# Transformer block with conv and pooling mixer and slot-packed mixture of experts

A Trainium2 kernel in Tile, and a series of changes to it. Each change is traced through the code, then its result is given.

The kernel normalises 512 tokens, mixes them through a gated convolution and pooling stage, and routes each token to two of 32 experts. Token entries are packed into slots of 128 rows; for each slot `gather` fetches rows of `h1d` by index, `gate_up`, `act`, `atr` and `down` run the experts, and weights stream in through `pump`. Results of the slots before `CMB` go through the DRAM tile `yd`, from which `fetch` gathers rows per token and `collect` adds them to `tok`; later slots are added by one-hot matmuls in `scatter` or by the selectors of the last slots. Entries over an expert's capacity are handled in `overflow` under a runtime `tc.If`. Tiles that share a tag take turns in its slots, and tracked reads and writes of each tile, `yd` and `h1d` included, order the engines and DMAs.

## The inputs

The reference program's inputs, by name, type and shape:

~~~text
x: float32 [1, 512, 1024]
p: float32 [1, 1, 512, 256]
ln_in_g: float32 [1024]
ln_in_b: float32 [1024]
w_in: float32 [1, 1024, 2048]
conv_w: float32 [1, 3, 512]
conv_b: float32 [1, 512]
pool_w: float32 [1, 4, 128, 128]
pool_scale: float32 [1, 512]
w_out: float32 [1, 1024, 1024]
ln1_g: float32 [1, 1024]
ln1_b: float32 [1, 1024]
w_rg: float32 [1, 1024, 4]
b_rg: float32 [1, 4]
w_re: float32 [1, 4, 1024, 8]
b_re: float32 [1, 4, 8]
w_gate: float32 [1, 4, 8, 1024, 256]
w_up: float32 [1, 4, 8, 1024, 256]
w_down: float32 [1, 4, 8, 256, 1024]
w_pg: float32 [1, 1024, 1024]
b_pg: float32 [1, 1024]
w_ple: float32 [1, 256, 1024]
ln2_g: float32 [1, 1024]
ln2_b: float32 [1, 1024]
~~~

## The kernel

This version passes the check below. Parts that the changes do not touch are left out, as marked.

~~~python
import numpy as np
from contextlib import ExitStack
import concourse.bass as bass
import concourse.tile as tile
from concourse import mybir
from concourse.bass import ds
from concourse._compat import with_exitstack
F32 = mybir.dt.float32
F32R = mybir.dt.float32r
BF16 = mybir.dt.bfloat16
F16 = mybir.dt.float16
U32 = mybir.dt.uint32
I32 = mybir.dt.int32
AF = mybir.ActivationFunctionType
OP = mybir.AluOpType
AX = mybir.AxisListType
PSUM = bass.MemoryType.PSUM
DRAM = bass.MemoryType.DRAM
P = 128
T = 512
NC = T // P
D = 1024
KD = D // P
E = 32
EPG = 8
NG = 4
F = 256
CK = 3
WINDOWS = (2, 4, 8, 16)
ALPHA = 2.0 ** 0.25
EPS = 1e-5
NST = 4
SEQ = 'qhpqhpqpppp'
_Q = [tuple((18 + 4 * i + j, 32) for j in range(4)) for i in range(3)]
_H = [((4, 96), (30, 32)), ((5, 96), (31, 32))]
_P = [((6 + 2 * i, 64), (7 + 2 * i, 64)) for i in range(6)]
ORDER_S = [((0, 64), (1, 64)), ((2, 64), (3, 64))] + [{"q": _Q, "h": _H, "p": _P}[k].pop(0) for k in SEQ]
# ... lines 38 to 54 left out
NS = len(SLOTS)
NOV = 8
CMB = NS - 5
_c = {}
_n = 0
for _name, _w in (("ident", 128), ("lg", 8), ("lb", 8), ("l1g", 8), ("l1b", 8),
                  ("cw", 12), ("cb", 4), ("psc", 4), ("rcnt", 16), ("rb", 40),
                  ("keyrow", 32), ("keycol", 1), ("ecol", 1), ("g0col", 1), ("endcol", 1), ("capcol", 1),
                  ("tok1", 4), ("utri", 128), ("iota", 512)):
    _c[_name] = slice(_n, _n + _w)
    _n += _w
NPAR = _n
NPA = _c["lb"].stop
ROWS = ("ln_in_g", "ln_in_b", "ln1_g", "ln1_b", "ln2_g", "ln2_b", "b_pg")
BIG = 8192.0
def _host(I):
# ... lines 71 to 74 left out
    par[:, _c["utri"]] = t[:, None] < t[None, :]
    par[:, _c["iota"]] = np.arange(512)
    par[:, _c["tok1"]] = t[:, None] + 1 + 128 * np.arange(4)
    for k, n in (("lg", "ln_in_g"), ("lb", "ln_in_b"), ("l1g", "ln1_g"), ("l1b", "ln1_b")):
        par[:, _c[k]] = f(n).reshape(8, P).T
# ... lines 80 to 93 left out
    blk = lambda a, n: np.stack([kp(a[:, j:j + n], n) for j in range(0, a.shape[1], n)])
    wr = np.concatenate([f("w_rg")[0], np.zeros((D, 4), np.float32)] + [f("w_re")[0][g] for g in range(NG)], axis=1)
    gu = np.concatenate([f("w_gate")[0].reshape(E, D, F), f("w_up")[0].reshape(E, D, F)], axis=2)
    wx = np.empty((E, 3, P, 2048), np.float32)
    wx[:, :2] = gu.reshape(E, 2, 4, P, 512).transpose(0, 1, 3, 2, 4).reshape(E, 2, P, 2048)
# ... lines 99 to 114 left out
def block_kernel(ctx: ExitStack, tc: tile.TileContext, I, out):
    nc = tc.nc
    V, A, G, PE, SP = nc.vector, nc.scalar, nc.gpsimd, nc.tensor, nc.sync
    const = ctx.enter_context(tc.tile_pool(name="const", bufs=1))
    p1 = ctx.enter_context(tc.tile_pool(name="p1", bufs=1))
    small = ctx.enter_context(tc.tile_pool(name="small", bufs=1))
    ps = ctx.enter_context(tc.tile_pool(name="ps", bufs=1, space=PSUM))
    dram = ctx.enter_context(tc.tile_pool(name="dram", bufs=1, space=DRAM))
# ... lines 123 to 125 left out
    def pst(tag, nm="", shape=(P, 512), dt=F32):
        _pi[0] += 1
        banks[tag].append(banks[tag].pop(0))
        return ps.tile(list(shape), dt, tag=f"b{banks[tag][-1]}", name=f"{tag}{_pi[0]}_{nm}")
    def sm(nm, *shape, dt=F32, tag=None, bufs=1):
        return small.tile([P, *shape], dt, tag=tag or nm, bufs=bufs, name=nm)
    def s32(nm, *shape, dt=F32):
        return small.tile([E, *shape], dt, tag=nm, name=nm)
    def tmp(tag, bufs, shape, nm, dt=F32):
        return p1.tile(shape, dt, tag=tag, bufs=bufs, name=nm)
    par = const.tile([P, NPAR], F32, name="par")
    C = {k: par[:, v] for k, v in _c.items()}
    idn = C["ident"]
    tok = const.tile([P, NC, D], F32, name="tok")
    wrt = const.tile([P, KD, 40], F32, name="wrt")
    ob = const.tile([P, P], BF16, name="ob")
    ub = const.tile([P, P], BF16, name="ub")
    onr = const.tile([P, P], F32R, name="onr")
    onf = onr.bitcast(F32)
    eps_t = const.tile([P, 1], F32, name="eps_t")
    sgn = const.tile([P, 1], F32, name="sgn")
    h1d = dram.tile([1 + T, D], F32, name="h1d")
    yd = dram.tile([CMB * P, D], F32, name="yd")
    SLOT = {}
    def mm3(o, lh, ll, rh, rl, start, stop):
        PE.matmul(o, lh, rh, start=start, stop=False)
        PE.matmul(o, lh, rl, start=False, stop=False)
        PE.matmul(o, ll, rh, start=False, stop=stop)
    stt_, mvt, rst, nmt = {}, {}, {}, {}
    def ln_part(key, src, h, n=2):
        if h == 0:
            stt_[key] = sm(f"st{key}", n, 6, tag=f"st{n}", bufs=4)
        V.bn_stats(stt_[key][:, h, :], src[:, h * (D // n):(h + 1) * (D // n)])
    def ln_var(key):
        mvt[key] = sm(f"mv{key}", 2, tag="mv", bufs=4)
        V.bn_aggr(mvt[key], stt_[key])
        rst[key] = sm(f"rs{key}", 1, tag="rs", bufs=4)
        A.activation(rst[key], mvt[key][:, 1:2], AF.Sqrt, bias=eps_t)
    def ln_rs(key):
        V.reciprocal(rst[key], rst[key])
    def ln_nm(key):
        nmt[key] = sm(f"nm{key}", 1, tag="nm", bufs=4)
        V.tensor_scalar(nmt[key], mvt[key][:, 0:1], rst[key], -1.0, OP.mult, OP.mult)
    raws, wsp = {}, {}
    def load_raw(n, parts=1):
        raws[n] = tmp(f"raw{n % 2}", 1, [P, 2, D], f"raw_{n}")
        if n < 8:
            src = I["win"][ORDER[n]]
        else:
            src = I["wout"][n - 8].rearrange("p (j k) n -> p j (k n)", j=2)
        for j in range(parts):
            js = slice(j * 2 // parts, (j + 1) * 2 // parts)
            SP.dma_start(raws[n][:, js, :], src[:, js, :])
    def parts(n):
        if n < 10:
            t = [tmp(f"wsp{2 * (n % 2) + i}", 1, [P, 2, D], f"ws_{n}_{i}", F32R) for i in range(2)]
# ... lines 182 to 190 left out
    def w_high(n, j, copy):
        copy(wsp[n][0][j], raws[n][:, j, :])
    def w_low(n, j, eng, ks=slice(0, D)):
        eng.tensor_sub(wsp[n][1][j][:, ks], raws[n][:, j, ks], wsp[n][0][j][:, ks].bitcast(F32))
    def split(n, js=(0, 1), eng=None):
        if n not in wsp:
            parts(n)
        for j in js:
            w_high(n, j, A.copy)
            w_low(n, j, eng or V)
    ORDER = [4, 2, 0, 6, 7, 5, 3, 1]
    for c in range(2):
        for h in range(2):
            SP.dma_start(tok[:, c, h * 512:(h + 1) * 512], I["x"][c * P:(c + 1) * P, h * 512:(h + 1) * 512])
    SP.dma_start(par[:, 0:NPA], I["par"][:, 0:NPA])
    for n in range(2):
        raws[n] = tmp(f"raw{n}", 1, [P, 2, D], f"raw_{n}")
    SP.dma_start(raws[0][:, 0, :], I["win"][ORDER[0]][:, 0, :])
    SP.dma_start(raws[0][:, 1, :], I["win"][ORDER[0]][:, 1, :])
    SP.dma_start(raws[1][:, 0, :], I["win"][ORDER[1]][:, 0, :])
    for c in (2, 3):
        SP.dma_start(tok[:, c, :], I["x"][c * P:(c + 1) * P])
    SP.dma_start(raws[1][:, 1, :], I["win"][ORDER[1]][:, 1, :])
    SP.dma_start(par[:, NPA:], I["par"][:, NPA:])
    mx = tmp("mx", 1, [P, 2080], "mx")
    fy = [mx[:, 0:T], mx[:, T:2 * T]]
    cz, poolw = mx[:, 1024:1026 + T], mx[:, 1540:2052].rearrange("p (g n) -> p g n", g=4)
    SP.dma_start(poolw, I["poolw"])
    bc = tmp("bc", 1, [P, 2, D], "bc0")
    for j in range(2):
        SP.dma_start(bc[:, j, :], I["rows"][j:j + 1].broadcast_to([P, D]))
    SP.dma_start(wrt, I["wr"])
    G.memset(eps_t, EPS)
    G.memset(ob, 1.0)
# ... lines 225 to 236 left out
    def norm0(c, eng, hs=(0, 1)):
        for h in hs:
            t = tok[:, c, h * 512:(h + 1) * 512]
            if eng is A:
                A.activation(t, t, AF.Identity, bias=nmt[c], scale=rst[c])
            elif eng is G:
                G.tensor_scalar(t, t, rst[c], nmt[c], OP.mult, OP.add)
            else:
                V.tensor_scalar(t, t, mvt[c][:, 0:1], rst[c], OP.subtract, OP.mult)
    def place0(half, k):
        return PLACE[k] if half == 0 else (k // 2, k % 2)
    PLACE = [(0, 0), (1, 0), (2, 0), (2, 1), (3, 0), (3, 1), (4, 0), (5, 0)]
# ... lines 249 to 269 left out
    def high0(half, kk):
        sl = slice(half * 256, half * 256 + 256)
        A.copy(hTh2[kk][:, :, sl], fulls[half, kk])
    def low0(half, kk, eng):
        sl = slice(half * 256, half * 256 + 256)
        eng.tensor_sub(hTl2[kk][:, :, sl], fulls[half, kk], hTh2[kk][:, :, sl].bitcast(F32))
# ... lines 276 to 288 left out
    LO, HI = slice(0, 512), slice(512, D)
# ... lines 290 to 362 left out
    def put_y(k, full):
        for i in range(2):
            f = full[:, i * 256:(i + 1) * 256]
            A.copy(yTh[i][:, k, :], f)
            V.tensor_sub(yTl[i][:, k, :], f, yTh[i][:, k, :].bitcast(F32))
    pm = {}
    px = tmp("ra0", 1, [P, 4, T], "px", F32R)
    pws = [tmp(tag, 1, [P, T], "pws", F32R) for tag in ("pm", "rw")]
    def pool_w():
        w = poolw.rearrange("p g n -> p (g n)")
        A.copy(pws[0], w)
        V.tensor_sub(pws[1], w, pws[0].bitcast(F32))
# ... lines 375 to 391 left out
    def pool_split(g):
        i, m = 2 * (g % 2), pm[g]
        A.copy(px[:, i, :], m)
        V.tensor_sub(px[:, i + 1, :], m, px[:, i, :].bitcast(F32))
# ... lines 396 to 405 left out
    def conv_epi(b, i, u):
# ... lines 407 to 415 left out
            cw = lambda k: C["cw"][:, k * 4 + i:k * 4 + i + 1]
            V.tensor_scalar(t, z[:, 0:T], cw(0), C["cb"][:, i:i + 1], OP.mult, OP.add)
            for k in (1, 2):
                V.scalar_tensor_tensor(t, z[:, k:k + T], cw(k), t, OP.mult, OP.add)
            zbuf[i] = t
        else:
            fy.reverse()
            full = fy[0]
            V.tensor_mul(full, u, zbuf[i])
            put_y(i, full)
    zrow = tmp("full", 2, [4, 256], "zrow")
    G.memset(zrow, 0.0)
    G.dma_start(h1d[0:1, :].rearrange("o (a n) -> (o a) n", a=4), zrow)
    zt = tmp("h1T", 1, [P, D], "zt")
    G.memset(zt, 0.0)
    for s in range(CMB):
        SP.dma_start(yd[s * P:(s + 1) * P, :], zt)
    def residual0():
        for j in range(2):
            A.mul(bc[:, j, :], bc[:, j, :], ALPHA)
        for c in range(NC):
            G.tensor_mul(tok[:, c, :], tok[:, c, :], bc[:, 0, :])
            G.tensor_add(tok[:, c, :], tok[:, c, :], bc[:, 1, :])
        bc1 = tmp("bc", 1, [P, 2, D], "bc1")
        for j in range(2):
            SP.dma_start(bc1[:, j, :], I["rows"][2 + j:3 + j].broadcast_to([P, D]))
        return bc1
    wrg, rbb = const.tile([P, KD, 40], F32, name="wrg"), const.tile([P, 40], F32, name="rbb")
    b1r = {}
    def router_prep(kk):
        for k in range(4 * kk, 4 * kk + 4):
            G.tensor_scalar(wrg[:, k, :], wrt[:, k, :], C["l1g"][:, k:k + 1], 0.0, OP.mult, OP.add)
        b1r[kk] = tmp("full", 2, [P, 4, 40], f"b1r{kk}")
        ks = slice(4 * kk, 4 * kk + 4)
        G.tensor_tensor(b1r[kk], wrt[:, ks, :], C["l1b"][:, ks].unsqueeze(2).broadcast_to([P, 4, 40]), OP.mult)
    def router_bias():
        a, b = b1r[0], b1r[1]
        G.tensor_add(a, a, b)
        G.tensor_add(a[:, 0:2, :], a[:, 0:2, :], a[:, 2:4, :])
        G.tensor_add(a[:, 0, :], a[:, 0, :], a[:, 1, :])
    def router_bias2():
        p = pst("t", "rb")
        PE.matmul(p[:, 0:40], onf, b1r[0][:, 0, :], start=True, stop=True)
        V.tensor_tensor(rbb, p[:, 0:40], C["rb"], OP.add)
    ple = {}
    def ple_bias():
        raw, hi = tmp("vp", 1, [34, 512], "bpgr"), tmp("pm", 1, [34, 512], "bpgh", F32R)
        r = tmp("rw", 1, [34, 512], "bpg", F32R)
        for h in range(2):
            hs = slice(32 * h, 32 * h + 2)
            b, bh, one2 = raw[hs, :], hi[hs, :], idn[hs, 32 * h + 1:32 * h + 2]
            SP.dma_start(b, I["rows"][6:7, h * 512:(h + 1) * 512].broadcast_to([2, 512]))
            G.tensor_scalar(sgn[hs, :], one2, -2.0, 1.0, OP.mult, OP.add)
            G.tensor_copy(bh, b)
            G.tensor_scalar(b, b, one2, 0.0, OP.mult, OP.add)
            G.tensor_scalar(bh.bitcast(F32), bh.bitcast(F32), sgn[hs, :], 0.0, OP.mult, OP.add)
            G.tensor_add(r[hs, :], b, bh.bitcast(F32))
            ple["b", h] = r[hs, :]
    def ple_loads():
        ple["pT"] = [tmp(("vp", "pm")[k], 1, [P, T], f"pT{k}") for k in range(2)]
        for k in range(2):
            SP.dma_start(ple["pT"][k], I["pT"][:, k, :])
    def ple_loads2(j):
        ple["w", j] = tmp("sp", 2, [P, 2, 256], f"wple{j}")
        SP.dma_start(ple["w", j], I["wple"][j])
    pend = []
    for n in range(8):
# ... lines 483 to 533 left out
    W = {}
    regs = {}
    clk, ready = {"pe": 0.0, "dma": -2.0}, {}
    def pump(n=99, eng=SP):
        while pieces and n and len(free) + 90 * (pieces[0][0] == "rest") > keep[0]:
            n -= 1
            kind, r, j = pieces[0]
            if kind != "pg" and r >= NST and "eid" not in regs:
                return
            pieces.pop(0)
            if "eid" in regs:
                clk["dma"] = max(clk["dma"], clk["pe"] + 1.5) + (2.92 if kind in ("pg", "x") else 1.46)
            if kind == "rest":
                SP.dma_start(W["x", r, j][0][:, 1024:], I["wx"][ds(regs[r], 1), j, :, 1024:].rearrange("o p n -> p (o n)"))
                ready["x", r, j] = clk["dma"] + 2.0
                continue
            tag = free.pop(0)
            w = tmp(tag, 1, [P, 2048], f"w_{kind}{r}_{j}")
            if kind == "pg":
                eng.dma_start(w, I["wpg"][r])
            elif r < NST:
                eng.dma_start(w, I["wx"][r, j])
            else:
                if r not in regs or eng is not SP:
                    reg = eng.value_load(regs["eid"][r:r + 1, 0:1], min_val=0, max_val=E - 1)
                    if eng is SP:
                        regs[r] = reg
                else:
                    reg = regs[r]
                n_ = 2048 if kind == "x" else 1024
                eng.dma_start(w[:, 0:n_], I["wx"][ds(reg, 1), j, :, 0:n_].rearrange("o p n -> p (o n)"))
            key = (kind if kind == "pg" else "x", r, j)
            W[key] = (w, tag)
            ready[key] = clk["dma"] + 2.0
    bc2, ytags = [], []
    def done(*keys):
        for k in keys:
            tag = W.pop(k)[1]
            if tag is None:
                continue
            if tag == "bc" and len(pieces) < 26:
                bc2.append(tmp("bc", 1, [P, 2, D], "bc2"))
            elif k[0] == "x" and k[2] == YK and not ytags:
                ytags.append(tag)
            else:
                free.append(tag)
        pump()
    lrow = {}
    def last_load():
        for i, tag in enumerate(("vp", "pm", "sp", "sp")):
            lrow[i] = tmp(tag, 2 if tag == "sp" else 1, [1, 512], f"row2{i}")
            SP.dma_start(lrow[i], I["rows"][4 + i // 2:5 + i // 2, (i % 2) * 512:(i % 2) * 512 + 512])
    def last_rows():
        assert bc2
        for i in range(4):
            G.partition_broadcast(bc2[0][:, i // 2, (i % 2) * 512:(i % 2) * 512 + 512], lrow[i])
# ... lines 590 to 601 left out
        def add():
            V.tensor_add(tok[:, c, js], tok[:, c, js], o[:, 0:256])
            ln_part(f"1{c}", tok[:, c, :], j, 4)
        return add
    def ln1(c):
        key = f"1{c}"
        ln_var(key)
        ln_rs(key)
        for h in range(2):
            hs = slice(h * 512, (h + 1) * 512)
            V.tensor_scalar(tok[:, c, hs], tok[:, c, hs], mvt[key][:, 0:1], rst[key], OP.subtract, OP.mult)
    xnT = {}
    def tr1(c):
        for kk in range(2):
            pt = pst("t", f"tr{c}{kk}")
            for k in range(4):
                PE.transpose(pt[:, k * P:(k + 1) * P], tok[:, c, (4 * kk + k) * P:(4 * kk + k + 1) * P], idn)
            xnT[c, kk] = fy[kk].rearrange("p (k t) -> p k t", t=P)
            (V.tensor_copy if kk == 1 and c < 3 else A.copy)(xnT[c, kk], pt.rearrange("p (k t) -> p k t", t=P))
    def h1t(c):
        for k in range(KD):
            A.activation(h1T[:, k, c * P:(c + 1) * P], xnT[c, k // 4][:, k % 4, :], AF.Identity,
                         bias=C["l1b"][:, k:k + 1], scale=C["l1g"][:, k:k + 1])
    def affine1(c, eng=G):
        G.tensor_mul(tok[:, c, :], tok[:, c, :], bc1[:, 0, :])
        G.tensor_add(tok[:, c, :], tok[:, c, :], bc1[:, 1, :])
        eng.dma_start(h1d[1 + c * P:1 + (c + 1) * P, :], tok[:, c, :])
    def scale1(c):
        G.tensor_scalar(tok[:, c, :], tok[:, c, :], ALPHA, 0.0, OP.mult, OP.add)
    L = sm("L", NC, 40)
# ... lines 632 to 635 left out
    def router(c):
        rps[c] = pst("t", f"lg{c}")
        for k in range(KD):
            PE.matmul(rps[c][:, 0:40], xnT[c, k // 4][:, k % 4, :], wrg[:, k, :], start=(k == 0), stop=(k == KD - 1))
# ... lines 640 to 680 left out
            def add():
                V.tensor_mul(st["s"], st["z"][:, 256:512], st["s"])
                G.tensor_add(tok[:, c, js], tok[:, c, js], st["s"])
# ... lines 684 to 690 left out
    def there():
        if not quanta:
            return False
        j = quanta[0][0]
        return j == 0 or (("pg", j, 0) in W and max(ready["pg", j, 0], ready.get(("w", j), 0)) < clk["pe"])
    def fill(n):
        while n > 0 and quanta and (n > 500 or there()):
            quanta.pop(0)[1]()
            clk["pe"] += 0.43
            n -= 1
    def fill_until(*keys):
        t, n = max(ready[k] for k in keys), 0
        while there() and clk["pe"] + 0.43 * LEAN < t and n < MAXF:
            fill(1)
            n += 1
        clk["pe"] = max(clk["pe"], t)
# ... lines 707 to 772 left out
    cmp = s32("cmp", E, dt=BF16)
    V.tensor_scalar(cmp, kr, kc, None, OP.is_lt)
    V.tensor_copy(cnt, cnp[0:E, E:E + 1])
    rkp = pst("t", "rank")
    PE.matmul(rkp[0:E, 0:E], ob[0:E, 0:E], cmp, start=True, stop=True)
    roT = s32("roT", E, dt=BF16)
    V.tensor_scalar(roT, rkp[0:E, 0:E], C["ecol"][0:E, :], None, OP.is_equal)
    et, ef = s32("et", E), s32("ef", 1)
    V.tensor_tensor(et, roT, C["iota"][0:E, 0:E], OP.mult)
    V.tensor_reduce(ef, et, AX.X, OP.add)
    fill(FILL[3])
# ... lines 784 to 789 left out
    for c in range(NC):
        for c2 in range(c + 1):
            PE.matmul(pos3[:, c, :], ob if c2 < c else ub, Ab[:, c2, :], start=(c2 == 0), stop=False)
        PE.matmul(pos3[:, c, :], g0r, roT, start=False, stop=True)
    fill(FILL[4])
    def bcE(a):
        return a.unsqueeze(1).broadcast_to([P, NC, E])
    gp = sm("gp", NC, E)
    V.tensor_tensor(gp, pos3, bcE(ends), OP.is_ge)
    V.scalar_tensor_tensor(gp, gp, BIG, pos3, OP.mult, OP.add)
    gq = sm("gq", 2 * NC, E)
    def lists(gp, iotas, ns, nm, oq):
        V.tensor_tensor(gq.rearrange("p (i c) e -> p i c e", i=2), A12,
                        gp.unsqueeze(1).broadcast_to([P, 2, NC, E]), OP.mult)
        gi, si = sm("gi", 2 * NC, 1, dt=I32), sm("si", 2 * NC, 1, dt=I32)
        with nc.allow_low_precision(reason="whole numbers"):
            V.tensor_reduce(gi, gq, AX.X, OP.add)
        V.tensor_scalar(si, gi, 7, None, OP.arith_shift_right)
        gm = sm("gm", 2 * NC, 1, dt=I32)
        V.tensor_scalar(gm, gi, 127, None, OP.bitwise_and)
        osl = sm("osl", 2 * NC, ns, dt=F16, tag="osl")
        V.tensor_tensor(osl, iotas.unsqueeze(1).broadcast_to([P, 2 * NC, ns]),
                        si.broadcast_to([P, 2 * NC, ns]), OP.is_equal)
        r = sm("r0", 2, NC, ns, dt=F16)
        G.tensor_tensor(r, osl.rearrange("p (i c) s -> p i c s", i=2),
                        C["tok1"].unsqueeze(1).unsqueeze(3).broadcast_to([P, 2, NC, ns]), OP.mult)
        oq = oq.rearrange("p (a q) -> p a q", q=P)
        V.tensor_tensor(oq, C["iota"][:, 0:P].unsqueeze(1).broadcast_to([P, 2 * NC, P]),
                        gm.broadcast_to([P, 2 * NC, P]), OP.is_equal)
        tp = pst("t", f"tab{nm}")
        for a in range(2 * NC):
            PE.matmul(tp[:, 0:ns], oq[:, a, :], r[:, a // NC, a % NC, :], start=(a == 0), stop=(a == 2 * NC - 1))
        idx, tkf, non = sm("idx" + nm, ns, dt=I32), sm("tkf" + nm, ns), sm("non", ns)
        V.tensor_scalar(non, tp[:, 0:ns], 0.0, BIG, OP.is_equal, OP.mult)
        V.tensor_tensor(idx, tp[:, 0:ns], non, OP.add)
        V.tensor_scalar(tkf, tp[:, 0:ns], -1.0, None, OP.add)
        return oq, osl, idx, tkf, gi
    def slot_weights(oq, osl, ns, nm, ob_):
        tp = pst("t", f"wt{nm}")
        ob_ = ob_.rearrange("p (a q) -> p a q", q=P)
        V.tensor_copy(ob_, oq)
        for j in range(3):
            r3 = sm(f"r3{j}", 2 * NC, ns, dt=BF16, tag=f"r{(j + 1) % 3}")
            V.tensor_tensor(r3, osl, wparts[j].rearrange("p i c -> p (i c)").unsqueeze(2).broadcast_to(
                [P, 2 * NC, ns]), OP.mult)
            for a in range(2 * NC):
                PE.matmul(tp[:, 0:ns], ob_[:, a, :], r3[:, a, :], start=(j == 0 and a == 0),
                          stop=(j == 2 and a == 2 * NC - 1))
        wsl = sm("wsl" + nm, ns)
        V.tensor_copy(wsl, tp[:, 0:ns])
        return wsl
    xgs, xTs, gps, ohs, acts, aTs, ys = {}, {}, {}, {}, {}, {}, {}
    def gather(s, idx, i, dst=None):
        xgs[s] = xrow[s % 2] if dst is None else dst
        clk["dma"] += 1.46
        G.indirect_dma_start(out=xgs[s], out_offset=None, in_=h1d,
                             in_offset=bass.IndirectOffsetOnAxis(ap=idx[:, i:i + 1], axis=0),
                             bounds_check=T, oob_is_err=False)
    def xtr(s, dst=None):
        xTs[s] = tmp("x2", 1, [P, KD, P], f"xT{s}") if dst is None else dst
        for kk in range(2):
            pt = pst("t", f"xt{s}{kk}")
            for k in range(4):
                PE.transpose(pt[:, k * P:(k + 1) * P], xgs[s][:, (4 * kk + k) * P:(4 * kk + k + 1) * P], idn)
            A.copy(xTs[s][:, 4 * kk:4 * kk + 4, :], pt.rearrange("p (k t) -> p k t", t=P))
    def gate_up(s, lanes, kh, mid=None):
        if kh == 0:
            gps[s] = pst("g", f"gu{s}")
        g = gps[s]
        for k in range(4 * kh, 4 * kh + 4):
            if mid and k % 4 == 2:
                mid()
            for q, m, r in lanes:
                PE.matmul(g[q:q + m, :], xTs[s][:, k, q:q + m],
                          W["x", r, kh][0][:, (k % 4) * 512:(k % 4 + 1) * 512],
                          start=(k == 0), stop=(k == KD - 1), tile_position=(0, q))
        clk["pe"] += 3.45
        done(*[("x", r, kh) for r in dict.fromkeys(r for _, _, r in lanes)])
    def act(s, wsl, tkf, i, oh=None):
        g = gps[s]
        sa = tmp("ct", 2, [P, 2, F], f"sa{s}")
# ... lines 871 to 875 left out
        acts[s] = sa
        if s == NS - 1 or s < CMB:
            return
        ohs[s] = tmp("cv", 2, [P, T], f"oh{s}", F32R) if oh is None else oh
        V.tensor_scalar(ohs[s], C["iota"], tkf[:, i:i + 1], None, OP.is_equal)
    def atr(s):
        pt = pst("t", f"at{s}")
        for c in range(2):
            PE.transpose(pt[:, c * P:(c + 1) * P], acts[s][:, 1, c * P:(c + 1) * P], idn)
        aTs[s] = tmp("full", 2, [P, 2, P], f"aT{s}")
        A.copy(aTs[s], pt[:, 0:2 * P].rearrange("p (c t) -> p c t", t=P))
    def down(s, lanes, y2=None):
        if s == NS - 1:
            y2 = ys[s] = tmp("x2", 1, [P, 2, 512], f"y{s}")
        elif s < CMB:
            if s == 0:
                ys["d"] = tmp(ytags[0], 1, [P, 2, D], "yrows")
            y2 = ys["d"][:, s % 2, :]
        else:
            if y2 is None:
                y2 = tmp(ytags[0], 1, [P, 2, D], f"y{s}", F32R)
                ys[s] = yh, yl = y2[:, 0, :], y2[:, 1, :]
            else:
                ys[s] = yh, yl = y2, None
        yp = [pst("gt"[h] if s == NS - 1 else "u", f"y{s}{h}") for h in range(2)]
        for c, h in ((0, 0), (0, 1), (1, 0), (1, 1)) if s == NS - 1 else ((0, 0), (1, 0), (0, 1), (1, 1)):
# ... lines 902 to 906 left out
            if c == 0:
                continue
            if s == NS - 1:
                A.copy(y2[:, h, :], yp[h])
                continue
            if s < CMB:
                (A.copy if h == 0 else V.tensor_copy)(y2[:, hs], yp[h])
                continue
            A.copy(yh[:, hs], yp[h])
            if yl is not None:
                V.tensor_sub(yl[:, hs], yp[h], yh[:, hs].bitcast(F32))
        if s < CMB:
            G.indirect_dma_start(out=yd, out_offset=bass.IndirectOffsetOnAxis(ap=yto[:, s:s + 1], axis=0),
                                 in_=y2, in_offset=None, bounds_check=CMB * P - 1, oob_is_err=False)
        clk["pe"] += 3.6
        done(*[("x", r, 2) for r in dict.fromkeys(r for _, _, r in lanes)])
    ygs = {}
    def fetch(c, tag):
        ygs[c] = tmp(tag, 1, [P, 2, D], f"yg{c}")
        V.memset(ygs[c], 0.0)
        clk["dma"] += 2.92
        for i in range(2):
            a = i * NC + c
            G.indirect_dma_start(out=ygs[c][:, i, :], out_offset=None, in_=yd,
                                 in_offset=bass.IndirectOffsetOnAxis(ap=yix[:, a, :], axis=0),
                                 bounds_check=CMB * P - 1, oob_is_err=False)
    def collect(c):
        for i in range(2):
            V.tensor_add(tok[:, c, :], tok[:, c, :], ygs[c][:, i, :])
    def scatter(s, cs=range(NC), mid=None, hs=(0, 1)):
        yh, yl = ys[s]
        for c in cs:
            for h in hs:
                if mid and h:
                    mid()
                w = slice(h * 512, (h + 1) * 512)
                o = pst("u", f"sc{s}{c}{h}")
                PE.matmul(o, ohs[s][:, c * P:(c + 1) * P], yh[:, w], start=True, stop=yl is None)
                if yl is not None:
                    PE.matmul(o, ohs[s][:, c * P:(c + 1) * P], yl[:, w], start=False, stop=True)
                V.tensor_add(tok[:, c, w], tok[:, c, w], o)
            clk["pe"] += 0.88
    xrow = [tmp(f"x{i}", 1, [P, D], f"xrow{i}") for i in range(2)]
    for i in range(2):
        G.memset(xrow[i], 0.0)
    eid = s32("eid", 1, dt=I32)
    G.tensor_copy(eid, ef)
    A.copy(warm[0:E, :], ef)
    pump(99, A)
    regs["eid"] = eid
    pump(PUMPS[2])
    oq, osl, idx, tkf, gcol = lists(gp, C["iota"][:, 0:NS], NS, "m", tmp("cv", 2, [P, T], "oqm").bitcast(F16))
    gather(0, idx, 0)
    gather(1, idx, 1)
    scale1(2)
    scale1(3)
    gx, wt, dd, dn = sm("gx", NC, NG), sm("wt", 2, NC), sm("dd", NC, 1), sm("dn", NC, 1)
    gsum = sm("gsum", NC, 1)
    V.tensor_tensor(gx, L[:, :, 0:NG], mg[:, :, 0:1].broadcast_to([P, NC, NG]), OP.subtract)
    V.tensor_tensor(dd, me[:, :, 1:2], me[:, :, 0:1], OP.subtract)
    A.activation(gx, gx, AF.Exp)
    A.activation(dd, dd, AF.Exp)
    V.tensor_reduce(gsum, gx, AX.X, OP.add)
    V.reciprocal(gsum, gsum)
    V.tensor_scalar(dn, dd, 1.0, None, OP.add)
# ... lines 972 to 975 left out
    pump()
    V.tensor_copy(wt[:, 0, :].unsqueeze(2), dn)
    V.tensor_tensor(wt[:, 1, :].unsqueeze(2), dd, dn, OP.mult)
    wparts = [sm(f"wp{j}", 2, NC, dt=BF16) for j in range(3)]
    for j in range(3):
        V.tensor_copy(wparts[j], wt)
        if j < 2:
            V.tensor_tensor(wt, wt, wparts[j], OP.subtract)
    fill(FILL[5])
    xtr(0)
    gather(2, idx, 2)
    wsl = slot_weights(oq, osl, NS, "m", tmp("cv", 2, [P, T], "oqb").bitcast(BF16))
    for add in hold[1:]:
        add()
    hold.clear()
    pump()
    fill(FILLB)
    yin, yix = sm("yin", 2 * NC, 1, tag="wt"), sm("yix", 2 * NC, 1, dt=I32)
    V.tensor_scalar(yin, gcol, float(CMB * P), BIG, OP.is_ge, OP.mult)
    V.tensor_tensor(yix, gcol, yin, OP.add)
    yto, yof = sm("yto", CMB, dt=I32), sm("yof", CMB, tag="gx")
    V.tensor_scalar(yof, C["iota"][:, 0:CMB], float(P), C["tok1"][:, 0:1], OP.mult, OP.add)
    V.tensor_scalar(yin[:, 0:CMB, 0], tkf[:, 0:CMB], 0.0, BIG, OP.is_lt, OP.mult)
    V.scalar_tensor_tensor(yto, yof, -1.0, yin[:, 0:CMB, 0], OP.add, OP.add)
    gate_up(0, SLOTS[0], 0)
    fill(FILLC)
    gate_up(0, SLOTS[0], 1)
    ov, ui, u = s32("ov", 1), s32("ui", 1, dt=I32), s32("u", 1, dt=BF16)
    nov_t = small.tile([1, 1], I32, tag="nov", name="nov")
    def units():
        capp, capb = pst("t", "cap"), s32("capb", 1, dt=BF16)
        V.tensor_copy(capb, C["capcol"][0:E, :])
        PE.matmul(capp[0:E, 0:1], roT, capb, start=True, stop=True)
        V.tensor_tensor(ov, cnt, capp[0:E, 0:1], OP.subtract)
        V.tensor_scalar(ui, ov, 0.0, 31.0, OP.max, OP.add)
        V.tensor_scalar(ui, ui, 5, None, OP.arith_shift_right)
        V.tensor_copy(u, ui)
    def units_sum():
        nvp = pst("t", "nov")
        PE.matmul(nvp[0:1, 0:1], u, ob[0:E, 0:1], start=True, stop=True)
        V.tensor_copy(nov_t, nvp[0:1, 0:1])
    def overflow(nov, spare):
        kept = dict(clk)
        with tc.If(nov > 0):
            place = [W[k][0] for k in spare]
            ocp, orp, eop = pst("t", "offc"), pst("t", "offr"), pst("u", "eov")
            scr, rest, xgo = place[4], place[5], place[6][:, 0:D]
            oho, yo = rest[:, 0:T], rest[:, T:T + D]
            wf, wi = rest[:, T + D:T + D + E], rest[:, T + D + E:T + D + 4 * E].bitcast(I32)
            fa, fb = scr[:, 0:512], scr[0:E, 512:640].bitcast(BF16)
            base, go = fa[:, 0:E], fa[:, P:P + NC * E].rearrange("p (c e) -> p c e", e=E)
            ur, om, om2 = fb[:, 0:P], fb[:, P:P + E], fb[:, P + E:P + 2 * E]
            off, offe = s32("off", 1), s32("offe", 1)
            PE.matmul(ocp[0:E, 0:1], ub[0:E, 0:E], u, start=True, stop=True)
            V.tensor_copy(off, ocp[0:E, 0:1])
            V.tensor_tensor(offe, off, u, OP.add)
            V.tensor_scalar(om, C["iota"][0:E, 0:E], off, None, OP.is_ge)
            V.tensor_scalar(om2, C["iota"][0:E, 0:E], offe, None, OP.is_lt)
            V.tensor_tensor(om, om, om2, OP.mult)
            V.tensor_copy(ur, C["ecol"][0:E, :].broadcast_to([E, P]))
            PE.matmul(eop[:, 0:E], ur, om, start=True, stop=True)
            V.tensor_scalar(wf, eop[:, 0:E], 3.0 * P, C["tok1"][:, 0:1], OP.mult, OP.add)
            for i in range(3):
                V.tensor_scalar(wi[:, i * E:(i + 1) * E], wf, i * P - 1.0, None, OP.add)
            V.tensor_copy(ur, u.broadcast_to([E, P]))
            PE.matmul(orp[:, 0:E], ur, ub[0:E, 0:E], start=True, stop=True)
            V.scalar_tensor_tensor(base, orp[:, 0:E], 32.0, ends, OP.mult, OP.subtract)
            V.tensor_scalar(go, gp, BIG, 2.0 * BIG, OP.is_lt, OP.mult)
            V.tensor_tensor(go, go, gp, OP.add)
            V.tensor_tensor(go, go, bcE(base), OP.add)
            V.tensor_scalar(go, go, -BIG, None, OP.add)
            oqo, oslo, idxo, tkfo, _ = lists(go, C["iota"][:, 0:NOV], NOV, "o", scr[:, 1024:1536].bitcast(F16))
            wslo = slot_weights(oqo, oslo, NOV, "o", scr[:, 1536:2048].bitcast(BF16))
            def quad(j):
                s = NS + j
                lanes = [(32 * l, 32, ("v", j, l)) for l in range(4)]
                def load(i):
                    for l in range(4):
                        k = i * E + 4 * j + l
                        G.indirect_dma_start(out=place[l], out_offset=None, in_=I["wx"].rearrange("e i p n -> (e i p) n"),
                                             in_offset=bass.IndirectOffsetOnAxis(ap=wi[:, k:k + 1], axis=0),
                                             bounds_check=3 * E * P - 1, oob_is_err=False)
                        W["x", ("v", j, l), i] = (place[l], None)
                gather(s, idxo, j, xgo)
                xtr(s, scr[:, 0:D].rearrange("p (k t) -> p k t", t=P))
                for kh in range(2):
                    load(kh)
                    gate_up(s, lanes, kh)
                act(s, wslo, tkfo, j, oho)
                atr(s)
                load(2)
                down(s, lanes, yo)
                scatter(s)
                if j + 1 < NOV:
                    with tc.If(nov > 4 * (j + 1)):
                        quad(j + 1)
            quad(0)
            for k in spare:
                _, r, i = k
                SP.dma_start(W[k][0], I["wx"][ds(regs[r], 1), i, :, :].rearrange("o p n -> p (o n)"))
        clk.update(kept)
    tsp, sel, zr = {}, {}, []
    def split_tok(c, eng):
        hs, ls = tsp["h"][:, c, :], tsp["l", c // 2][:, c % 2, :]
        A.copy(hs, tok[:, c, :])
        eng.tensor_sub(ls, tok[:, c, :], hs.bitcast(F32))
        tsp[c] = (hs, ls)
    def token_column(*tag):
        t = tmp(*tag, [P, P], "tkc")
        V.tensor_copy(t, tkf[:, NS - 1:NS].broadcast_to([P, P]))
        return t
    def token_row(t):
        pt = pst("t", "tkr")[:, 0:P]
        PE.transpose(pt, t, idn)
        return pt
    def selectors(pt):
        s = NS - 1
        sr = tmp(free.pop(0), 1, [P, NC + 3, P], "sel", F32R)
        for c in range(NC):
            sel[c] = sr[:, c, :]
            V.tensor_scalar(sel[c], pt, 1.0, C["tok1"][:, c:c + 1], OP.add, OP.is_equal)
        for i, k in enumerate((s - 2, s - 1, "own")):
            sel[k] = sr[:, NC + i, :]
            V.tensor_scalar(sel[k], pt, tkf[:, (s - 2 + i):(s - 1 + i)], None, OP.is_equal)
        sf = sel["own"] = sel["own"].bitcast(F32)
        dn_, to, to3 = sm("drop", 2), sm("to", 1, dt=I32), sm("to3", 1, dt=I32)
        drop, neg = dn_[:, 0:1], dn_[:, 1:2]
        tu = tmp("ct", 2, [P, P], "tu")
# ... lines 1104 to 1113 left out
        sel["to3"] = to3
    def take(key, rows, start=False):
        for h in range(2):
            for i in range(2):
                PE.matmul(zr[h], sel[key], rows[i][:, h * 512:(h + 1) * 512], start=start and i == 0, stop=False)
    def take_own(h):
        PE.matmul(zr[h], sel["own"], ys[NS - 1][:, h, :], start=False, stop=True)
    def ln_dve(c):
        key = f"2{c}"
        for h in range(2):
            ln_part(key, tok[:, c, :], h)
        mvt[key] = sm(f"mv{key}", 2, tag="mv", bufs=4)
        V.bn_aggr(mvt[key], stt_[key])
        nmt[key] = None
    def ln_sqrt(c):
        key = f"2{c}"
        rst[key] = sm(f"rs{key}", 1, tag="rs", bufs=4)
        A.activation(rst[key], mvt[key][:, 1:2], AF.Sqrt, bias=eps_t)
# ... lines 1132 to 1143 left out
    def affine_a(c, lo=0, hi=D):
        t = tok[:, c, lo:hi]
        V.scalar_tensor_tensor(t, t, mvt[f"2{c}"][:, 0:1], bc2[0][:, 0, lo:hi], OP.subtract, OP.mult)
    def affine_b(c, lo=0, hi=D):
        t = tok[:, c, lo:hi]
        V.scalar_tensor_tensor(t, t, rst[f"2{c}"], bc2[0][:, 1, lo:hi], OP.mult, OP.add)
    stores = []
    def store(c, lo=0, hi=D):
        stores.append(SP.dma_start(out[c * P:(c + 1) * P, lo:hi], tok[:, c, lo:hi]))
    def put(to, rows):
        return G.indirect_dma_start(out=out, out_offset=bass.IndirectOffsetOnAxis(ap=to[:, 0:1], axis=0),
                                    in_=rows, in_offset=None, bounds_check=T - 1, oob_is_err=False)
# ... lines 1156 to 1159 left out
        def first():
            scatter(p, (0,))
            ln_dve(0)
            ln_sqrt(0)
            scatter(p, (1,))
            ln_rs("20")
            ln_pool(0, 0, D)
            store(0)
# ... lines 1168 to 1212 left out
    for s in range(NS):
# ... lines 1214 to 1221 left out
        if s == OVS:
            held, keep[0] = keep[0], 99
            mine = {r for _, _, r in lanes}
            overflow(nov, [k for k in W if k[0] == "x" and k[1] >= NST and k[1] not in mine][-7:])
            keep[0] = held
        if s == NS - 2:
# ... lines 1228 to 1238 left out
        if s:
            fill_until(*[("x", r, 0) for r in rs])
            if s == NS - 4:
                t = token_column("rw", 1)
            gate_up(s, lanes, 0)
            if s == NS - 4:
                t = token_row(t)
            if s > CMB:
                scatter(s - 1, (0, 1))
            if s == CMB + 1:
                collect(0)
                collect(1)
                for c in (2, 3):
                    fetch(c, ygs["tag", c - 2])
            if s == CMB + 2:
                collect(2)
                collect(3)
                free += [ygs["tag", c] for c in range(2)]
            if s == NS - 4:
                selectors(t)
                keep[0] = 2
            if s == NS - 3:
                tsp["h"] = tmp("h1T", 1, [P, NC, D], "tokh", F32R)
                for i in range(2):
                    tsp["tag", i] = free.pop(0)
# ... lines 1264 to 1268 left out
            gate_up(s, lanes, 1)
        act(s, wsl, tkf, s)
        xtr(s + 1)
        if s + 3 < NS:
            gather(s + 3, idx, s + 3)
        if s > CMB:
            scatter(s - 1, (2,))
        else:
            fill(FILL0 if s == 0 else FILLD)
        if s == CMB:
            for c in range(2):
                ygs["tag", c] = free.pop(0)
                fetch(c, ygs["tag", c])
            keep[0] = 0
        atr(s)
        clk["pe"] += 1.2
        if s > CMB:
            scatter(s - 1, (3,), lambda: fill(MIDF))
        elif s:
            fill(MIDF)
        if s == NS - 3:
            split_tok(2, G)
            split_tok(3, G)
        fill(FILLS[s])
        if s == OVS - 3:
            units()
        if s == OVS - 2:
            units_sum()
        if s == OVS - 1:
            nov = nc.values_load(nov_t[0:1, 0:1], min_val=0, max_val=E)
        fill_until(*[("x", r, 2) for r in rs])
        if s == NS - 2:
            take(s - 1, ys[s - 1])
        down(s, lanes)
KEEP = {CMB - 1: 2, NS - 4: 3}
MIDF = 4
LNP = 512
WLAG = 2.0
HALVES = (0, 1, 2)
PG_AFTER = (1, 4, 6)
WARM = 56
PUMPS = (4, 2, 1)
FILL = (3, 2, 6, 0, 9, 12)
FILL0 = 4
FILLD = 2
OVS = 4
PA = 2
PGS = 0
YK = 1
FILLB = 0
FILLC = 4
FILLS = [2] * 13
LEAN = 1.0
MAXF = 10
def kernel(**inputs):
    import concourse.bacc as _bacc
    from concourse.bass_utils import run_bass_kernel_spmd as _run
    nc = _bacc.Bacc("TRN2", target_bir_lowering=False, num_devices=1)
    arrays = {k + "_in": np.ascontiguousarray(v) for k, v in _host(inputs).items()}
    I = {k[:-3]: nc.dram_tensor(k, v.shape, mybir.dt.from_np(v.dtype), kind="ExternalInput").ap()
         for k, v in arrays.items()}
    out = nc.dram_tensor("out_dram", (T, D), F32, kind="ExternalOutput").ap()
    with tile.TileContext(nc) as tc:
        block_kernel(tc, I, out)
    r = _run(nc, [arrays], core_ids=[0])
    return r.results[0]["out_dram"].reshape(1, T, D)
~~~

## The check

Each version is built for the chip and then run in the instruction-level simulator with its race detector on. The run must end, and the outputs must be finite and agree with the reference within bounds. A version can fail by a data race (a PSUM bank conflict among them), a semaphore race, a deadlock, NaN or inf, wrong values, a read of memory that it has not written, or a refusal by the build. The simulator fills memory that was never written with NaN and refuses most reads of bytes that still belong to an earlier tile. Tile gives a tile its slot at its first write; tiles of one tag take their slots in the order in which the code first writes them, while other ready work may be reordered; a deadlock over slots is found when the kernel is built.

## Change 1, to the kernel above

~~~diff
--- before.py
+++ after.py
@@ -145,7 +145,7 @@
     eps_t = const.tile([P, 1], F32, name="eps_t")
     sgn = const.tile([P, 1], F32, name="sgn")
     h1d = dram.tile([1 + T, D], F32, name="h1d")
-    yd = dram.tile([CMB * P, D], F32, name="yd")
+    yd = dram.tile([1 + CMB * P, D], F32, name="yd")
     SLOT = {}
     def mm3(o, lh, ll, rh, rl, start, stop):
         PE.matmul(o, lh, rh, start=start, stop=False)
@@ -425,11 +425,8 @@
             put_y(i, full)
     zrow = tmp("full", 2, [4, 256], "zrow")
     G.memset(zrow, 0.0)
-    G.dma_start(h1d[0:1, :].rearrange("o (a n) -> (o a) n", a=4), zrow)
-    zt = tmp("h1T", 1, [P, D], "zt")
-    G.memset(zt, 0.0)
-    for s in range(CMB):
-        SP.dma_start(yd[s * P:(s + 1) * P, :], zt)
+    for d in (h1d, yd):
+        G.dma_start(d[0:1, :].rearrange("o (a n) -> (o a) n", a=4), zrow)
     def residual0():
         for j in range(2):
             A.mul(bc[:, j, :], bc[:, j, :], ALPHA)
@@ -819,9 +816,8 @@
         tp = pst("t", f"tab{nm}")
         for a in range(2 * NC):
             PE.matmul(tp[:, 0:ns], oq[:, a, :], r[:, a // NC, a % NC, :], start=(a == 0), stop=(a == 2 * NC - 1))
-        idx, tkf, non = sm("idx" + nm, ns, dt=I32), sm("tkf" + nm, ns), sm("non", ns)
-        V.tensor_scalar(non, tp[:, 0:ns], 0.0, BIG, OP.is_equal, OP.mult)
-        V.tensor_tensor(idx, tp[:, 0:ns], non, OP.add)
+        idx, tkf = sm("idx" + nm, ns, dt=I32), sm("tkf" + nm, ns)
+        V.tensor_copy(idx, tp[:, 0:ns])
         V.tensor_scalar(tkf, tp[:, 0:ns], -1.0, None, OP.add)
         return oq, osl, idx, tkf, gi
     def slot_weights(oq, osl, ns, nm, ob_):
@@ -840,7 +836,7 @@
         return wsl
     xgs, xTs, gps, ohs, acts, aTs, ys = {}, {}, {}, {}, {}, {}, {}
     def gather(s, idx, i, dst=None):
-        xgs[s] = xrow[s % 2] if dst is None else dst
+        xgs[s] = tmp(f"x{s % 2}", 1, [P, D], f"xg{s}") if dst is None else dst
         clk["dma"] += 1.46
         G.indirect_dma_start(out=xgs[s], out_offset=None, in_=h1d,
                              in_offset=bass.IndirectOffsetOnAxis(ap=idx[:, i:i + 1], axis=0),
@@ -916,20 +912,18 @@
             if yl is not None:
                 V.tensor_sub(yl[:, hs], yp[h], yh[:, hs].bitcast(F32))
         if s < CMB:
-            G.indirect_dma_start(out=yd, out_offset=bass.IndirectOffsetOnAxis(ap=yto[:, s:s + 1], axis=0),
-                                 in_=y2, in_offset=None, bounds_check=CMB * P - 1, oob_is_err=False)
+            A.dma_start(yd[1 + s * P:1 + (s + 1) * P, :], y2)
         clk["pe"] += 3.6
         done(*[("x", r, 2) for r in dict.fromkeys(r for _, _, r in lanes)])
     ygs = {}
     def fetch(c, tag):
         ygs[c] = tmp(tag, 1, [P, 2, D], f"yg{c}")
-        V.memset(ygs[c], 0.0)
         clk["dma"] += 2.92
         for i in range(2):
             a = i * NC + c
             G.indirect_dma_start(out=ygs[c][:, i, :], out_offset=None, in_=yd,
                                  in_offset=bass.IndirectOffsetOnAxis(ap=yix[:, a, :], axis=0),
-                                 bounds_check=CMB * P - 1, oob_is_err=False)
+                                 bounds_check=CMB * P, oob_is_err=False)
     def collect(c):
         for i in range(2):
             V.tensor_add(tok[:, c, :], tok[:, c, :], ygs[c][:, i, :])
@@ -946,9 +940,6 @@
                     PE.matmul(o, ohs[s][:, c * P:(c + 1) * P], yl[:, w], start=False, stop=True)
                 V.tensor_add(tok[:, c, w], tok[:, c, w], o)
             clk["pe"] += 0.88
-    xrow = [tmp(f"x{i}", 1, [P, D], f"xrow{i}") for i in range(2)]
-    for i in range(2):
-        G.memset(xrow[i], 0.0)
     eid = s32("eid", 1, dt=I32)
     G.tensor_copy(eid, ef)
     A.copy(warm[0:E, :], ef)
@@ -990,13 +981,9 @@
     hold.clear()
     pump()
     fill(FILLB)
-    yin, yix = sm("yin", 2 * NC, 1, tag="wt"), sm("yix", 2 * NC, 1, dt=I32)
-    V.tensor_scalar(yin, gcol, float(CMB * P), BIG, OP.is_ge, OP.mult)
-    V.tensor_tensor(yix, gcol, yin, OP.add)
-    yto, yof = sm("yto", CMB, dt=I32), sm("yof", CMB, tag="gx")
-    V.tensor_scalar(yof, C["iota"][:, 0:CMB], float(P), C["tok1"][:, 0:1], OP.mult, OP.add)
-    V.tensor_scalar(yin[:, 0:CMB, 0], tkf[:, 0:CMB], 0.0, BIG, OP.is_lt, OP.mult)
-    V.scalar_tensor_tensor(yto, yof, -1.0, yin[:, 0:CMB, 0], OP.add, OP.add)
+    yin, yix = sm("yin", 2 * NC, 1), sm("yix", 2 * NC, 1, dt=I32)
+    V.tensor_scalar(yin, gcol, float(CMB * P), None, OP.is_lt)
+    V.scalar_tensor_tensor(yix, gcol, 1.0, yin, OP.add, OP.mult)
     gate_up(0, SLOTS[0], 0)
     fill(FILLC)
     gate_up(0, SLOTS[0], 1)
~~~

The change puts a zero row first in `yd`, stores slot rows plainly one row down, sends absent entries to row 0, drops the zero fills, and gives each gather its own tile. Two things are to be checked: whether `yix` names only rows of `yd` written before `fetch`, with the right contents, and whether each `xgs[s]` is fully written and gets its `x0`/`x1` slot in order.

`yd` now has 1 + `CMB * P` rows. `zrow` fills row 0, and `A.dma_start(yd[1 + s * P:1 + (s + 1) * P, :], y2)` fills all the others over the slots below `CMB`, so position g lies in row g + 1. `yix` is `(gcol + 1) * yin`, with `yin` 1 where `gcol` is below `CMB * P` and 0 elsewhere. It is therefore g + 1, at most `CMB * P`, or 0, the zero row. Every index passes the raised bounds check, so each gather writes all 128 rows and needs no memset. The stores precede `fetch` in the code, and the gathers wait on the tracked writes of `yd`.

`idx` is now token + 1, or 0 for an empty row, so it stays in 0 to 512. `h1d` has 513 rows: `zrow` wrote row 0 and `affine1` the rest, so each `xgs[s]` is written in full. Its gather is its first write. `gather(s + 3, ...)` follows `xtr(s + 1)`, the last reader of the tile of the same parity, and `gather(2, ...)` follows `xtr(0)`, so the slots pass on in order.

Verdict: it passes the check.

Result: the version passed the check.

## Change 2, to the kernel above

~~~diff
--- before.py
+++ after.py
@@ -145,7 +145,7 @@
     eps_t = const.tile([P, 1], F32, name="eps_t")
     sgn = const.tile([P, 1], F32, name="sgn")
     h1d = dram.tile([1 + T, D], F32, name="h1d")
-    yd = dram.tile([CMB * P, D], F32, name="yd")
+    yd = dram.tile([1 + CMB * P, D], F32, name="yd")
     SLOT = {}
     def mm3(o, lh, ll, rh, rl, start, stop):
         PE.matmul(o, lh, rh, start=start, stop=False)
@@ -916,14 +916,12 @@
             if yl is not None:
                 V.tensor_sub(yl[:, hs], yp[h], yh[:, hs].bitcast(F32))
         if s < CMB:
-            G.indirect_dma_start(out=yd, out_offset=bass.IndirectOffsetOnAxis(ap=yto[:, s:s + 1], axis=0),
-                                 in_=y2, in_offset=None, bounds_check=CMB * P - 1, oob_is_err=False)
+            A.dma_start(yd[1 + s * P:1 + (s + 1) * P, :], y2)
         clk["pe"] += 3.6
         done(*[("x", r, 2) for r in dict.fromkeys(r for _, _, r in lanes)])
     ygs = {}
     def fetch(c, tag):
         ygs[c] = tmp(tag, 1, [P, 2, D], f"yg{c}")
-        V.memset(ygs[c], 0.0)
         clk["dma"] += 2.92
         for i in range(2):
             a = i * NC + c
~~~

The change adds a row to `yd`, replaces the indirect scatter in `down` by a plain store that starts one row later, and removes the memset of `ygs[c]` in `fetch`. Two things are to be checked: whether `yix` names the row of `yd` into which `down` stored that token's result, and whether every row of `ygs[c]` that `collect` reads is written by the gathers.

`down` now stores row m of slot s at row 1 + 128s + m of `yd`. `yix` is still `V.tensor_tensor(yix, gcol, yin, OP.add)`, and an in-bounds `gcol` is 128s + m with nothing added. The gather for position g therefore reads row g, where position g - 1 was stored. Position 128, the first row of slot 1, reads row 128, which holds row 127 of slot 0. Position 0 reads row 0, which only the fill from `zt` wrote, so it receives zeros. Every in-bounds entry gets the row of another entry, an empty row or zeros.

The second place is a fault as well. `yix` still adds 8192 to positions of `CMB * P` or more, and the gathers skip those rows under `oob_is_err=False`. With the memset gone, they keep what the tag held before.

The shift is met first: the gathers already carry the wrong rows into `ygs[c]`, before `collect` reads the skipped ones. Both reach `tok` in `collect`, and the output is wrong.

Verdict: it gives wrong values.

Result: the version gave wrong values.

~~~text
output 0 (1, 512, 1024): relative error 1.371e-01 (under 2e-2 is asked for); farthest at (0, 216, 40): -10.987865447998047 for -2.9128353595733643
~~~

## Change 3, to the kernel above

~~~diff
--- before.py
+++ after.py
@@ -425,11 +425,8 @@
             put_y(i, full)
     zrow = tmp("full", 2, [4, 256], "zrow")
     G.memset(zrow, 0.0)
-    G.dma_start(h1d[0:1, :].rearrange("o (a n) -> (o a) n", a=4), zrow)
-    zt = tmp("h1T", 1, [P, D], "zt")
-    G.memset(zt, 0.0)
-    for s in range(CMB):
-        SP.dma_start(yd[s * P:(s + 1) * P, :], zt)
+    for d in (h1d, yd):
+        G.dma_start(d[0:1, :].rearrange("o (a n) -> (o a) n", a=4), zrow)
     def residual0():
         for j in range(2):
             A.mul(bc[:, j, :], bc[:, j, :], ALPHA)
~~~

The change replaces the zero fill of all of `yd` through `zt` by a write of `zrow` to its first row, beside the one to `h1d`. Two things are to be checked: whether every row of `yd` that an in-bounds `yix` names is written before `fetch` gathers it, and whether the write of `zrow` to row 0 of `yd` lands before `down` scatters a result there.

An in-bounds `yix` equals `gcol`, the position of a real entry below `CMB * P`. The same `gi` builds `osl` and `oq`, so at that slot and row the table sum is at least 1 and `tkf` at least 0. `yto` is 128s + p, plus 8192 only where `tkf` is below 0, so `down` scatters exactly the occupied rows to their positions. Each row that an in-bounds `yix` names is written by the `down` of its slot, in an iteration before `fetch`, and the gathers wait on those tracked writes. Rows of empty positions stay unwritten, but no index names them; out-of-bounds entries are skipped, and `V.memset(ygs[c], 0.0)` supplies their zeros.

The write of `zrow` to row 0 and the scatter of slot 0 are both issued on the Pool queue. The Trainium skill's page "DMA: Bandwidth & Descriptors" says a shared queue does not order two DMAs' writes; a wait on the first one's completion does. Both write the tracked tile `yd`, with `zrow`'s earlier in the code, so the scatter gets that wait and its row 0 remains.

Verdict: it passes the check.

Result: the version passed the check.

## Change 4, on top of change 1

~~~diff
--- before.py
+++ after.py
@@ -166,6 +166,10 @@
     def ln_nm(key):
         nmt[key] = sm(f"nm{key}", 1, tag="nm", bufs=4)
         V.tensor_scalar(nmt[key], mvt[key][:, 0:1], rst[key], -1.0, OP.mult, OP.mult)
+    def hint(label):
+        tc.no_sync_barrier()
+        tc.mark_branch_hint_location(label, engines=[mybir.EngineType.PE])
+        tc.no_sync_barrier()
     raws, wsp = {}, {}
     def load_raw(n, parts=1):
         raws[n] = tmp(f"raw{n % 2}", 1, [P, 2, D], f"raw_{n}")
@@ -425,8 +429,7 @@
             put_y(i, full)
     zrow = tmp("full", 2, [4, 256], "zrow")
     G.memset(zrow, 0.0)
-    for d in (h1d, yd):
-        G.dma_start(d[0:1, :].rearrange("o (a n) -> (o a) n", a=4), zrow)
+    G.dma_start(h1d[0:1, :].rearrange("o (a n) -> (o a) n", a=4), zrow)
     def residual0():
         for j in range(2):
             A.mul(bc[:, j, :], bc[:, j, :], ALPHA)
@@ -457,11 +460,14 @@
     ple = {}
     def ple_bias():
         raw, hi = tmp("vp", 1, [34, 512], "bpgr"), tmp("pm", 1, [34, 512], "bpgh", F32R)
-        r = tmp("rw", 1, [34, 512], "bpg", F32R)
+        r = tmp("rw", 1, [P, 512], "bpg", F32R)
+        bm = ple["bm"] = sm("bm", 2, dt=F32R)
+        G.memset(r.bitcast(F32), 0.0)
         for h in range(2):
             hs = slice(32 * h, 32 * h + 2)
             b, bh, one2 = raw[hs, :], hi[hs, :], idn[hs, 32 * h + 1:32 * h + 2]
             SP.dma_start(b, I["rows"][6:7, h * 512:(h + 1) * 512].broadcast_to([2, 512]))
+            G.tensor_add(bm[:, h:h + 1], idn[:, 32 * h:32 * h + 1], idn[:, 32 * h + 1:32 * h + 2])
             G.tensor_scalar(sgn[hs, :], one2, -2.0, 1.0, OP.mult, OP.add)
             G.tensor_copy(bh, b)
             G.tensor_scalar(b, b, one2, 0.0, OP.mult, OP.add)
~~~

The change defines a `hint` helper, writes `zrow` to `h1d` alone, and in `ple_bias` widens `r` to 128 zeroed partitions and builds a mask `bm`. Two things are to be checked: whether row 0 of `yd` holds zeros when `fetch` gathers it for entries whose `yix` is 0, and whether the memset of `r` takes the `rw` slot in order and precedes the bias rows.

In the version it starts from, `yix` is `(gcol + 1) * yin`, with `yin` 0 where `gcol` is `CMB * P` or more. Such entries exist, since five slots lie from `CMB` on and the last five entries of `ORDER_S` hold twelve of the 32 expert ranks; all of them name row 0. `down` stores at `yd[1 + s * P:1 + (s + 1) * P, :]`, so its rows begin at 1. The write of `zrow` was the only one to row 0 of `yd`, and it now goes to `h1d` alone. Index 0 passes the bounds check, so the first gather of `fetch` moves a never-written row, NaN, once for each such entry of its 128 tokens.

The second place holds. `G.memset(r.bitcast(F32), 0.0)` stands in `ple_bias` before the loop whose `G.tensor_add` was the first write of `r`, and no other `rw` tile is written between them. At 512 four-byte elements `r` needs what `pws[1]` already takes. The adds overwrite the same tile, so they follow the memset. Row 0 of `yd` remains unwritten and the gather reads NaN.

Verdict: it produces NaN or inf.

Result: the version produced NaN or inf.

~~~text
NonfiniteError: yd_80 has 53248 nan elements, 40.625% of the runs that the gather moves
~~~
